# Transformer layer with gated delta-rule and HGRN mixing, feed-forward and PLE

A Trainium2 kernel in raw Bass, and a series of changes to it. Each change is traced through the code, then its result is given.

The layer runs as a sequence of stages, each of which opens an `nc.Block()` with one instruction stream per engine; semaphores raised by `then_inc` and awaited by `wait_ge` order the streams. `stage_gdn_scan` and `stage_hgrn_scan` walk the 1024 tokens in `Fori(0, NT)`, eight chunks of 128 tokens with four heads, and carry a `state` tile in SBUF from chunk to chunk. In both, the vector engine stages the chunk and merges levels with `copy_predicated`, the tensor engine fills PSUM banks with transposes and matmuls, and the scalar engine takes exponentials and evacuates results; the HGRN scan also uses GpSimd for the `ql` products. Inside the chunk loops a threshold is a multiple of the chunk index `c` plus a constant, so each awaited semaphore must gain a fixed count per chunk. Before predicated copies, `alone` adds 1 to a semaphore called `passed`.

## The inputs

The reference program's inputs, by name, type and shape:

~~~text
x: float32 [1, 1024, 1024]
p: float32 [1, 1, 1024, 256]
mix_norm_pre: float32 [1, 1024]
mix_norm_post: float32 [1, 1024]
w_in: float32 [1, 1024, 4104]
hgrn_lb_logits: float32 [2, 512]
hgrn_out_norm: float32 [1, 128]
gdn_conv: float32 [1, 4, 1536]
gdn_a_log: float32 [1, 4]
gdn_dt_bias: float32 [1, 4]
gdn_out_norm: float32 [1, 128]
w_out: float32 [1, 1024, 1024]
ffn_norm_pre: float32 [1, 1024]
ffn_norm_post: float32 [1, 1024]
w_up: float32 [1, 1024, 5632]
ffn_conv: float32 [1, 3, 5632]
w_down: float32 [1, 2816, 1024]
w_ple: float32 [1, 256, 1024]
w_ple_gate: float32 [1, 1024, 1024]
ple_norm_post: float32 [1, 1024]
~~~

## The kernel

This version passes the check below. Parts that the changes do not touch are left out, as marked.

~~~python
from contextlib import ExitStack
import numpy as np
import concourse.bass as bass
from concourse import mybir
F32 = mybir.dt.float32
F32R = mybir.dt.float32r
U32 = mybir.dt.uint32
ALU = mybir.AluOpType
ACT = mybir.ActivationFunctionType
P = 128
SEQ = 1024
DM = 1024
HD = 128
NH = 4
DG = NH * HD
DIN = 8 * DG + 2 * NH
DFF = 2816
DPLE = 256
EPS = 1e-6
NT = SEQ // P
KT = DM // P
FT = DFF // P
GK, FK = 4, 3
LEVELS = 7
HALF = SEQ // 2
BANK = 512
C_MIXPRE = 0
C_FFNPRE = C_MIXPRE + KT
C_HNORM = C_FFNPRE + KT
C_GNORM = C_HNORM + 1
C_LB = C_GNORM + 1
C_GCONV = C_LB + 2 * NH
C_FCONV = C_GCONV + GK * 3 * NH
N_ROWS = C_FCONV
N_COLS = C_FCONV + FK * 2 * FT
class Kit:
    def __init__(self, nc, ctx):
        self.nc, self.ctx = nc, ctx
        self.psum = ctx.enter_context(nc.psum_tensor("psum", [P, 8, BANK], F32))
        c = lambda name, shape: ctx.enter_context(nc.sbuf_tensor(name, shape, F32))
# ... lines 41 to 48 left out
        self.lb = c("lb", [P, 2 * NH])
        self.sems = []
    def sem(self, name):
        self.sems.append(self.nc.alloc_semaphore(name))
        return self.sems[-1]
    def recycle(self):
        self.nc.clear_and_free_semaphores(self.sems)
        self.nc.all_engine_barrier()
        self.sems = []
def alone(eng, passed):
    eng.sem_inc(passed, 1)
def over_heads(ap):
    return ap.unsqueeze(1).broadcast_to([P, NH, ap.shape[1]])
def over_tokens(ap, n=P):
    return ap.unsqueeze(2).broadcast_to([P, ap.shape[1], n])
def heads(ap):
    return ap.rearrange("p (h t) -> p h t", h=NH)
def stage_setup(k, params):
    nc = k.nc
    made, loaded, turned, kept, soft = (k.sem("setup_" + n) for n in ("made", "loaded", "turned", "kept", "soft"))
    with ExitStack() as tmp:
        rows = tmp.enter_context(nc.sbuf_tensor("param_rows", [P, P], F32))
        frows = tmp.enter_context(nc.sbuf_tensor("ffn_conv_rows", [P, 2, P], F32))
        sm = tmp.enter_context(nc.sbuf_tensor("bound_work", [P, 6, NH], F32))
        half = FK * 2 * FT // 2
        with nc.Block() as block:
# ... lines 75 to 91 left out
            def _(pool):
                step = 0
                def kept_step(ins):
                    ins.then_inc(made, 1)
                    pool.wait_ge(made, step)
                for t, v in ((k.ident, 0.0), (k.ones, 1.0), (k.tri, 1.0), (k.future, 0.0), (k.mask, 0.0), (k.maskT, 0.0)):
                    step += 1
# ... lines 99 to 102 left out
                for lv in range(LEVELS):
                    m = 1 << lv
                    for t, side in ((k.mask, 1), (k.maskT, 0)):
# ... lines 106 to 109 left out
                        pool.memset(v, 1.0).then_inc(made, 1)
                pool.wait_ge(made, step)
                step += 1
                kept_step(pool.affine_select(out=k.ident[:], in_=k.ident[:], pattern=[[-1, P]],
# ... lines 114 to 135 left out
            def _(pe):
                pe.wait_ge(made, 8 + 2 * LEVELS + 1)
                pe.wait_ge(loaded, 128)
                pe.transpose(k.psum[:, 0, 0:N_ROWS], rows[0:N_ROWS, :], k.ident[0:N_ROWS, 0:N_ROWS]).then_inc(turned, 1)
                for i in range(2):
                    pe.transpose(k.psum[:, 1 + i, 0:half], frows[0:half, i, :],
                                 k.ident[0:half, 0:half]).then_inc(turned, 1)
            @block.vector
            def _(dve):
                dve.wait_ge(turned, 3)
                dve.tensor_copy(k.cols[:, 0:N_ROWS], k.psum[:, 0, 0:N_ROWS]).then_inc(kept, 1)
                for i in range(2):
# ... lines 148 to 164 left out
            def _(act):
                act.wait_ge(kept, 5)
                act.activation(sm[:, 3:5, :], sm[:, 1:3, :], ACT.Exp).then_inc(soft, 1)
def stage_rms(k, name, src, tiles, dst):
    nc = k.nc
    n = len(tiles)
    squared, rooted, inverted = (k.sem(name + s) for s in ("_squared", "_rooted", "_inverted"))
    with ExitStack() as tmp:
        stat = tmp.enter_context(nc.sbuf_tensor(name + "_stat", [P, 3, NT], F32))
        junk = tmp.enter_context(nc.sbuf_tensor(name + "_junk", [P, DM], F32))
        with nc.Block() as block:
            @block.scalar
            def _(act):
                for i, t in enumerate(tiles):
                    if i:
                        act.wait_ge(squared, i)
                    act.activation(junk[:], src[:, t, :], ACT.Square, accum_out=stat[:, 0, i:i + 1]).then_inc(squared, 1)
                act.wait_ge(squared, n)
                act.activation(stat[:, 1, 0:n], stat[:, 0, 0:n], ACT.Sqrt, bias=k.eps[:, 0:1],
                               scale=1.0 / DM).then_inc(rooted, 1)
            @block.vector
            def _(dve):
                dve.wait_ge(rooted, 1)
                dve.reciprocal(stat[:, 2, 0:n], stat[:, 1, 0:n]).then_inc(inverted, 1)
                dve.wait_ge(inverted, 1)
                for i, t in enumerate(tiles):
                    dve.tensor_scalar(dst[:, i, :], src[:, t, :], stat[:, 2, i:i + 1], None, ALU.mult)
# ... lines 192 to 197 left out
        def _(pe):
            for j, (kt, q) in enumerate(quads):
                if j >= 8:
                    pe.wait_ge(rest, j - 7)
                for i in range(4):
                    ins = pe.transpose(k.psum[:, j % 8, i * P:(i + 1) * P],
                                       src[:, tiles[4 * q + i], kt * P:(kt + 1) * P], k.ident[:])
                ins.then_inc(turned, 1)
        @block.scalar
        def _(act):
            for j, (kt, q) in enumerate(quads):
                act.wait_ge(turned, j + 1)
                s = scale(kt)
                act.activation(hi[:, kt, q * BANK:(q + 1) * BANK], k.psum[:, j % 8, :], ACT.Copy,
                               scale=1.0 if s is None else s).then_inc(rounded, 1)
        @block.vector
        def _(dve):
            for j, (kt, q) in enumerate(quads):
                dve.wait_ge(rounded, j + 1)
                s = scale(kt)
                dve.scalar_tensor_tensor(out=lo[:, kt, q * BANK:(q + 1) * BANK], in0=k.psum[:, j % 8, :],
                                         scalar=1.0 if s is None else s,
                                         in1=hi[:, kt, q * BANK:(q + 1) * BANK].bitcast(F32),
                                         op0=ALU.mult, op1=ALU.subtract).then_inc(rest, 1)
def stage_natural(k, name, hi, lo, t_tiles, n_k, weight, width, groups, take):
# ... lines 223 to 225 left out
    RING = 2
# ... lines 227 to 229 left out
    with ExitStack() as tmp:
        raw = tmp.enter_context(nc.sbuf_tensor(name + "_raw", [P, RING, width], F32))
        whi = tmp.enter_context(nc.sbuf_tensor(name + "_whi", [P, RING, width], F32R))
        wlo = tmp.enter_context(nc.sbuf_tensor(name + "_wlo", [P, RING, width], F32R))
        with nc.Block() as block:
            @block.sync
            def _(sp):
                for j, (g, kt) in enumerate(slabs):
                    if j >= RING:
                        sp.wait_ge(rest, j - RING + 1)
                    sp.dma_start(raw[:, j % RING, :], weight(g, kt)).then_inc(arrived[j % RING], 16)
# ... lines 241 to 255 left out
            def _(dve):
                for j in range(len(slabs)):
                    dve.wait_ge(rounded, j + 1)
                    dve.tensor_tensor(wlo[:, j % RING, :], raw[:, j % RING, :],
                                      whi[:, j % RING, :].bitcast(F32), ALU.subtract).then_inc(rest, 1)
# ... lines 261 to 275 left out
class Turned:
    def __init__(self, k, name, tmp, hi, lo, halves, pairs, weight):
# ... lines 278 to 282 left out
        self.raw = tmp.enter_context(nc.sbuf_tensor(name + "_raw", [P, 2, KT, P], F32))
        self.whi = [tmp.enter_context(nc.sbuf_tensor(f"{name}_whi{u}", [P, KT, P], F32R)) for u in range(2)]
        self.wlo = [tmp.enter_context(nc.sbuf_tensor(f"{name}_wlo{u}", [P, KT, P], F32R)) for u in range(2)]
# ... lines 286 to 304 left out
    def bank(self, u, half):
        return self.k.psum[:, u * self.halves + half, :]
# ... lines 307 to 330 left out
def slab(w, rows, at):
    return w[0:rows, bass.ds(at, P)].rearrange("(kt p) c -> p kt c", p=P)
def stage_gdn_project(k, hi, lo, w_in, qkv):
    nc = k.nc
    freed, tapped, smooth = k.sem("gconv_freed"), k.sem("gconv_tapped"), k.sem("gconv_smooth")
    with ExitStack() as tmp:
# ... lines 337 to 339 left out
        line = [tmp.enter_context(nc.sbuf_tensor(f"gconv_line{u}", [P, pad + SEQ], F32)) for u in range(2)]
        acc = [tmp.enter_context(nc.sbuf_tensor(f"gconv_acc{u}", [P, SEQ], F32)) for u in range(2)]
        with nc.Block() as block:
            @block.sync
            def _(sp):
                g.load(sp)
            @block.tensor
            def _(pe):
                g.multiply(pe)
# ... lines 349 to 385 left out
def stage_gdn_gates(k, hi, lo, w_in, a_log, dt_bias, small):
# ... lines 387 to 389 left out
    NG = 2 * NH
    with ExitStack() as tmp:
        t = lambda name, shape, dt=F32: tmp.enter_context(nc.sbuf_tensor(name, shape, dt))
# ... lines 393 to 397 left out
        with nc.Block() as block:
            @block.sync
            def _(sp):
                sp.dma_start(raw[:], slab(w_in, DM, DIN - P)).then_inc(s_in, 16)
                sp.dma_start(par[:, 0, :], a_log.partition_broadcast(P)).then_inc(s_in, 16)
                sp.dma_start(par[:, 1, :], dt_bias.partition_broadcast(P)).then_inc(s_in, 16)
            @block.scalar
            def _(act):
# ... lines 406 to 411 left out
                act.wait_ge(s_dve, 3)
                act.activation(z[:, 2], z[:, 1], ACT.Exp, scale=-1.0).then_inc(s_act, 1)
                act.activation(z[:, 7, 0, :], par[:, 0, :], ACT.Exp).then_inc(s_act, 1)
                act.wait_ge(s_act, 2)
                act.activation(z[:, 3], z[:, 2], ACT.Ln, bias=1.0).then_inc(s_act, 1)
                act.activation(small[:, 1], col[:, :, NH:NG], ACT.Sigmoid).then_inc(s_act, 1)
                act.wait_ge(s_dve, 10)
                act.activation(z[:, 4], small[:, 0], ACT.Exp).then_inc(s_act, 1)
                act.activation(small[:, 3], z[:, 6], ACT.Exp)
                act.activation(small[:, 4], z[:, 5], ACT.Exp)
# ... lines 422 to 464 left out
def stage_gdn_normalise(k, qkv):
    nc = k.nc
    s_sq, s_sum, s_log, s_exp, s_use = (k.sem("len_" + n) for n in ("sq", "sum", "log", "exp", "use"))
    with ExitStack() as tmp:
        sq = tmp.enter_context(nc.sbuf_tensor("len_sq", [P, 2, SEQ], F32))
        r = tmp.enter_context(nc.sbuf_tensor("len_r", [P, 2 * NH, SEQ], F32))
        n = 2 * NH
        with nc.Block() as block:
            @block.vector
            def _(dve):
                for m in range(n):
                    if m >= 2:
                        dve.wait_ge(s_sum, 2 * (m - 1))
                    dve.tensor_tensor(sq[:, m % 2, :], qkv[:, m, :], qkv[:, m, :], ALU.mult).then_inc(s_sq, 1)
                for m in range(n):
                    dve.wait_ge(s_exp, m + 1)
                    dve.tensor_tensor(qkv[:, m, :], qkv[:, m, :], r[:, m, :], ALU.mult)
            @block.tensor
            def _(pe):
                for m in range(n):
                    pe.wait_ge(s_sq, m + 1)
                    for half in range(2):
                        b = 2 * m + half
                        if b >= 8:
                            pe.wait_ge(s_log, b - 7)
                        pe.matmul(k.psum[:, b % 8, :], k.ones[:], sq[:, m % 2, half * BANK:(half + 1) * BANK],
                                  start=True, stop=True).then_inc(s_sum, 1)
            @block.scalar
            def _(act):
                for b in range(2 * n):
                    m, half = b // 2, b % 2
                    act.wait_ge(s_sum, b + 1)
                    is_q = m < NH
                    act.activation(r[:, m, half * BANK:(half + 1) * BANK], k.psum[:, b % 8, :], ACT.Ln,
                                   scale=float(HD) if is_q else 1.0,
                                   bias=k.eps[:, 1:2] if is_q else k.eps[:, 0:1]).then_inc(s_log, 1)
                act.wait_ge(s_log, 2 * n)
                for m in range(n):
                    act.activation(r[:, m, :], r[:, m, :], ACT.Exp, scale=-0.5).then_inc(s_exp, 1)
def stage_gdn_scan(k, qkv, small, o, ssq):
    nc = k.nc
    names = ("staged", "spread", "grams", "natural", "shifted", "decay", "masked", "eg", "lt", "prep", "seed",
             "y", "yout", "dd", "grown", "uw", "uwout", "ws", "vnew", "outs", "delta", "state", "oout", "step", "passed")
    s = {n: k.sem("gscan_" + n) for n in names}
    with ExitStack() as tmp:
        t = lambda name, n=DG: tmp.enter_context(nc.sbuf_tensor("gscan_" + name, [P, n], F32))
        kc, qc, vc, egb, dec, decb, lt, at, qd, x, xt, y = (
            t(n) for n in ("kc", "qc", "vc", "egb", "dec", "decb", "lt", "at", "qd", "x", "xt", "y"))
        kw, kd, vb, state = (t(n) for n in ("kw", "kd", "vb", "state"))
        u, w, vn = y, egb, decb
        junk = t("junk", HD)
        sc = t("sc", 5 * NH)
        scol = sc[:].rearrange("p (j h) -> p j h", h=NH)
        ps = k.psum
        hs = lambda ap, h: ap[:, h * P:(h + 1) * P]
        both = lambda ap, p: ap[:, p * 2 * P:(p + 1) * 2 * P]
        pairs2 = lambda ap: ap.rearrange("p (h t) -> p h t", h=2)
        GROW = 2 * LEVELS
        with nc.Block() as block:
            @block.vector
            def _(dve):
                dve.memset(state[:], 0.0).then_inc(s["state"], NH)
                def chunk(c):
                    base = c * 4
                    def own(ins, n):
                        ins.then_inc(s["step"], 1)
                        dve.wait_ge(s["step"], base + n)
                    span = bass.ds(c * P, P)
                    dve.wait_ge(s["outs"], c)
                    dve.wait_ge(s["state"], (c + 1) * NH)
                    dve.tensor_copy(heads(qc[:]), qkv[:, 0:NH, span])
                    dve.tensor_copy(heads(kc[:]), qkv[:, NH:2 * NH, span])
                    dve.tensor_copy(heads(vc[:]), qkv[:, 2 * NH:3 * NH, span])
                    dve.tensor_copy(scol, small[:, :, bass.ds(c, 1), :].rearrange("p j o h -> p j (o h)")).then_inc(s["staged"], 1)
                    dve.wait_ge(s["spread"], c + 1)
                    own(dve.tensor_tensor(heads(dec[:]), heads(ps[:, 0, :]), over_tokens(scol[:, 0, :]), ALU.subtract), 1)
                    dve.tensor_tensor(heads(dec[:]), heads(dec[:]), over_heads(k.future[:]), ALU.add).then_inc(s["shifted"], 1)
                    dve.tensor_copy(heads(x[:]), over_heads(k.ident[:]))
                    dve.tensor_copy(heads(xt[:]), over_heads(k.ident[:])).then_inc(s["step"], 1)
                    dve.wait_ge(s["eg"], c + 1)
                    dve.tensor_tensor(qd[:], qc[:], egb[:], ALU.mult).then_inc(s["step"], 1)
                    dve.wait_ge(s["decay"], c + 1)
                    own(dve.tensor_tensor(decb[:], dec[:], ps[:, 1, :], ALU.mult), 4)
                    dve.wait_ge(s["grams"], c + 1)
                    dve.scalar_tensor_tensor(out=lt[:], in0=ps[:, 2, :], scalar=-1.0, in1=decb[:], op0=ALU.mult,
                                             op1=ALU.mult).then_inc(s["lt"], 1)
                    dve.tensor_tensor(at[:], ps[:, 3, :], dec[:], ALU.mult)
                    dve.wait_ge(s["natural"], c + 1)
                    dve.tensor_tensor(heads(kw[:]), heads(ps[:, 4, :]), over_tokens(scol[:, 2, :]), ALU.mult)
                    dve.tensor_tensor(heads(kd[:]), heads(ps[:, 4, :]), over_tokens(scol[:, 3, :]), ALU.mult)
                    dve.tensor_tensor(heads(vb[:]), heads(ps[:, 5, :]), over_tokens(scol[:, 1, :]), ALU.mult).then_inc(s["prep"], 1)
                    dve.wait_ge(s["lt"], c + 1)
                    for p in range(2):
                        alone(dve, s["passed"])
                        dve.copy_predicated(pairs2(both(xt, p)), k.mask[:, 0, :].bitcast(U32).unsqueeze(1).broadcast_to([P, 2, P]),
                                            pairs2(both(lt, p)))
                        dve.wait_ge(s["y"], c * GROW + p + 1)
                        alone(dve, s["passed"])
                        dve.copy_predicated(pairs2(both(x, p)), k.maskT[:, 0, :].bitcast(U32).unsqueeze(1).broadcast_to([P, 2, P]),
                                            pairs2(ps[:, 6 + p, 0:2 * P])).then_inc(s["grown"], 1)
                    for lv in range(1, LEVELS):
                        for p in range(2):
                            dve.wait_ge(s["dd"], c * (GROW - 2) + 2 * (lv - 1) + p + 1)
                            alone(dve, s["passed"])
                            if lv < LEVELS - 1:
                                dve.copy_predicated(pairs2(both(x, p)),
                                                    k.maskT[:, lv, :].bitcast(U32).unsqueeze(1).broadcast_to([P, 2, P]),
                                                    pairs2(ps[:, 4 + p, 0:2 * P]))
                            dve.copy_predicated(pairs2(both(xt, p)),
                                                k.mask[:, lv, :].bitcast(U32).unsqueeze(1).broadcast_to([P, 2, P]),
                                                pairs2(ps[:, 4 + p, 2 * P:4 * P])).then_inc(s["grown"], 1)
                    dve.wait_ge(s["uwout"], c + 1)
                    dve.wait_ge(s["ws"], c + 1)
                    dve.tensor_tensor(vn[:], u[:], ps[:, 2, :], ALU.subtract).then_inc(s["vnew"], 1)
                    dve.wait_ge(s["delta"], c + 1)
                    for h in range(NH):
                        dve.scalar_tensor_tensor(out=hs(state, h), in0=hs(state, h), scalar=scol[:, 4, h:h + 1],
                                                 in1=hs(ps[:, 4, :], h), op0=ALU.mult, op1=ALU.add).then_inc(s["state"], 1)
                with dve.Fori(0, NT) as c:
                    chunk(c)
            @block.scalar
            def _(act):
                def chunk(c):
                    act.wait_ge(s["ws"], c)
                    act.wait_ge(s["shifted"], c + 1)
                    act.activation(egb[:], ps[:, 0, :], ACT.Exp).then_inc(s["eg"], 1)
                    act.activation(dec[:], dec[:], ACT.Exp).then_inc(s["decay"], 1)
                    for lv in range(1, LEVELS):
                        for p in range(2):
                            act.wait_ge(s["y"], c * GROW + 2 * lv + p + 1)
                            act.activation(both(y, p), ps[:, 6 + p, 0:2 * P], ACT.Copy).then_inc(s["yout"], 1)
                    act.wait_ge(s["uw"], c + 1)
                    act.activation(w[:], ps[:, 1, :], ACT.Copy)
                    act.activation(u[:], ps[:, 0, :], ACT.Copy).then_inc(s["uwout"], 1)
                    act.wait_ge(s["outs"], c + 1)
                    act.activation(o[:, bass.ds(c, 1), :].rearrange("p o n -> p (o n)"), ps[:, 3, :], ACT.Copy)
                    for h in range(NH):
                        ins = act.activation(junk[:], hs(ps[:, 3, :], h), ACT.Square, accum_out=ssq[:, bass.ds(c * NH + h, 1)])
                        ins.then_inc(s["oout"], 1)
                        act.wait_ge(s["oout"], c * NH + h + 1)
                with act.Fori(0, NT) as c:
                    chunk(c)
            @block.tensor
            def _(pe):
                def chunk(c):
                    pe.wait_ge(s["staged"], c + 1)
                    pe.wait_ge(s["oout"], c * NH)
                    for h in range(NH):
                        pe.transpose(hs(ps[:, 0, :], h), scol[:, 0, h:h + 1].to_broadcast([P, P]), k.ident[:])
                    for h in range(NH):
                        ins = pe.transpose(hs(ps[:, 1, :], h), scol[:, 1, h:h + 1].to_broadcast([P, P]), k.ident[:])
                    ins.then_inc(s["spread"], 1)
                    for h in range(NH):
                        pe.matmul(hs(ps[:, 2, :], h), hs(kc, h), hs(kc, h), start=True, stop=True)
                        ins = pe.matmul(hs(ps[:, 3, :], h), hs(kc, h), hs(qc, h), start=True, stop=True)
                    ins.then_inc(s["grams"], 1)
                    for h in range(NH):
                        pe.transpose(hs(ps[:, 4, :], h), hs(kc, h), k.ident[:])
                        ins = pe.transpose(hs(ps[:, 5, :], h), hs(vc, h), k.ident[:])
                    ins.then_inc(s["natural"], 1)
                    pe.wait_ge(s["lt"], c + 1)
                    for lv in range(LEVELS):
                        for p in range(2):
                            if lv:
                                pe.wait_ge(s["grown"], c * GROW + 2 * (lv - 1) + p + 1)
                            for h in (2 * p, 2 * p + 1):
                                ins = pe.matmul(hs(ps[:, 6 + p, :], h - 2 * p), hs(lt, h), hs(x, h) if lv else k.ident[:], start=True, stop=True)
                            ins.then_inc(s["y"], 1)
                        if lv == 0:
                            pe.wait_ge(s["prep"], c + 1)
                            continue
                        for p in range(2):
                            pe.wait_ge(s["yout"], c * (GROW - 2) + 2 * (lv - 1) + p + 1)
                            for h in (2 * p, 2 * p + 1):
                                if lv < LEVELS - 1:
                                    pe.matmul(hs(ps[:, 4 + p, :], h - 2 * p), hs(xt, h), hs(y, h), start=True, stop=True)
                                ins = pe.matmul(hs(ps[:, 4 + p, :], h - 2 * p + 2), hs(y, h), hs(xt, h), start=True, stop=True)
                            ins.then_inc(s["dd"], 1)
                    pe.wait_ge(s["grown"], (c + 1) * GROW)
                    for h in range(NH):
                        pe.matmul(hs(ps[:, 0, :], h), hs(xt, h), hs(vb, h), start=True, stop=True)
                        ins = pe.matmul(hs(ps[:, 1, :], h), hs(kw, h), hs(xt, h), start=True, stop=True)
                    ins.then_inc(s["uw"], 1)
                    pe.wait_ge(s["uwout"], c + 1)
                    pe.wait_ge(s["state"], (c + 1) * NH)
                    for h in range(NH):
                        ins = pe.matmul(hs(ps[:, 2, :], h), hs(w, h), hs(state, h), start=True, stop=True)
                    ins.then_inc(s["ws"], 1)
                    pe.wait_ge(s["vnew"], c + 1)
                    for h in range(NH):
                        pe.matmul(hs(ps[:, 3, :], h), hs(qd, h), hs(state, h), start=True, stop=False)
                        ins = pe.matmul(hs(ps[:, 3, :], h), hs(at, h), hs(vn, h), start=False, stop=True)
                    ins.then_inc(s["outs"], 1)
                    for h in range(NH):
                        ins = pe.matmul(hs(ps[:, 4, :], h), hs(kd, h), hs(vn, h), start=True, stop=True)
                    ins.then_inc(s["delta"], 1)
                with pe.Fori(0, NT) as c:
                    chunk(c)
def stage_gate_outputs(k, name, o, ssq, mix, at):
    nc = k.nc
    rooted, inverted = k.sem(name + "_rooted"), k.sem(name + "_inverted")
    with ExitStack() as tmp:
        r = tmp.enter_context(nc.sbuf_tensor(name + "_r", [P, 2, NT * NH], F32))
        with nc.Block() as block:
            @block.scalar
            def _(act):
                act.activation(r[:, 0, :], ssq[:], ACT.Sqrt, bias=k.eps[:, 0:1], scale=1.0 / HD).then_inc(rooted, 1)
            @block.vector
            def _(dve):
                dve.wait_ge(rooted, 1)
                dve.reciprocal(r[:, 1, :], r[:, 0, :]).then_inc(inverted, 1)
                dve.wait_ge(inverted, 1)
                for c in range(NT):
                    for h in range(NH):
                        dst = mix[:, c, at + h * P:at + (h + 1) * P]
                        dve.scalar_tensor_tensor(out=dst, in0=o[:, c, h * P:(h + 1) * P],
                                                 scalar=r[:, 1, c * NH + h:c * NH + h + 1], in1=dst,
                                                 op0=ALU.mult, op1=ALU.mult)
# ... lines 683 to 689 left out
                def _(sp):
                    g.load(sp)
                @block.tensor
                def _(pe):
                    g.multiply(pe)
                @block.scalar
                def _(act):
                    g.round(act, 0, 0, first=True)
                    g.round(act, 0, 1, first=True)
                    def pair(i, more):
                        for u in range(2):
                            for half in range(2):
                                act.wait_ge(g.summed, (2 * i + u) * 2 + half + 1)
                                act.activation(dst[:, bass.ds(2 * i + u, 1), half * BANK:(half + 1) * BANK]
                                               .rearrange("p o t -> p (o t)"), g.bank(u, half), func).then_inc(g.taken, 1)
                            if more:
                                g.round(act, i + 1, u)
                    g.each_pair(act, pair)
                @block.vector
                def _(dve):
                    for i in range(NH // 2):
                        for u in range(2):
                            g.remainder(dve, i, u)
def stage_hgrn_decay(k, f, kk, b):
    nc = k.nc
    bounded, logged = k.sem("hdecay_bounded"), k.sem("hdecay_logged")
    with ExitStack() as tmp:
        keep = tmp.enter_context(nc.sbuf_tensor("hdecay_keep", [P, SEQ], F32))
# ... lines 718 to 731 left out
                    dve.tensor_tensor_scan(b[:, h, :], keep[:], f[:, h, :], 0.0, ALU.mult, ALU.add)
            @block.scalar
            def _(act):
                for h in range(NH):
                    act.wait_ge(bounded, NH + 3 + h)
                    act.activation(f[:, h, :], f[:, h, :], ACT.Ln).then_inc(logged, 1)
def stage_hgrn_scan(k, q, kk, b, v, o, ssq):
    nc = k.nc
    names = ("staged", "late", "early", "expd", "qs", "ks", "level", "placed", "edge", "edged", "qkd",
             "turned", "natural", "outs", "delta", "state", "oout", "passed", "zero")
    s = {n: k.sem("hscan_" + n) for n in names}
    with ExitStack() as tmp:
        t = lambda name, n=DG: tmp.enter_context(nc.sbuf_tensor("hscan_" + name, [P, n], F32))
        bc, kc, qc, vc, sc, qd, kdt, kd, state, e0, e1 = (
            t(n) for n in ("bc", "kc", "qc", "vc", "sc", "qd", "kdt", "kd", "state", "e0", "e1"))
        ed = [t(f"ed{i}") for i in range(2)]
        ql = [t(f"ql{i}") for i in range(LEVELS)]
        kl = [t(f"kl{i}") for i in range(LEVELS)]
        junk = t("junk", HD)
# ... lines 751 to 758 left out
        with nc.Block() as block:
            @block.vector
            def _(dve):
                dve.memset(state[:], 0.0).then_inc(s["state"], NH)
                for i in range(LEVELS):
                    dve.memset(ql[i][:], 0.0)
                    dve.memset(kl[i][:], 0.0)
                dve.memset(sc[:], 0.0).then_inc(s["zero"], 1)
                dve.wait_ge(s["zero"], 1)
                def chunk(c):
                    span = bass.ds(c * P, P)
                    dve.wait_ge(s["delta"], c)
                    dve.wait_ge(s["placed"], c * (LEVELS + 1))
                    dve.tensor_copy(heads(bc[:]), b[:, :, span])
                    dve.tensor_copy(heads(qc[:]), q[:, :, span])
                    dve.tensor_copy(heads(kc[:]), kk[:, :, span])
                    dve.tensor_copy(vc[:], v[:, bass.ds(c, 1), :].rearrange("p o n -> p (o n)")).then_inc(s["staged"], 1)
                    dve.wait_ge(s["staged"], c + 1)
                    dve.tensor_tensor(heads(e1[:]), heads(bc[:])[:, :, P - 1:P].broadcast_to([P, NH, P]),
                                      heads(bc[:]), ALU.subtract).then_inc(s["edge"], 1)
                    def differences(lv):
                        m = 1 << lv
                        if lv >= 2:
                            dve.wait_ge(s["qs"], c * LEVELS + lv - 1)
                            dve.wait_ge(s["ks"], c * LEVELS + lv - 1)
                        dve.tensor_tensor(half(ed[lv % 2], m, 1), half(bc, m, 1), middle(m), ALU.subtract)
                        dve.tensor_tensor(half(ed[lv % 2], m, 0), middle(m), half(bc, m, 0), ALU.subtract).then_inc(s["late"], 1)
                    def place(lv, mask):
                        dve.wait_ge(s["level"], c * (LEVELS + 1) + lv + 1)
                        dve.wait_ge(s["placed"], c * (LEVELS + 1) + lv)
                        alone(dve, s["passed"])
                        dve.copy_predicated(heads(sc[:]), over_heads(mask.bitcast(U32)),
                                            heads(ps[:, lv % 4, :])).then_inc(s["placed"], 1)
                    differences(0)
                    differences(1)
                    dve.wait_ge(s["edged"], c + 1)
                    dve.tensor_tensor(qd[:], qc[:], e0[:], ALU.mult)
                    dve.tensor_tensor(kdt[:], kc[:], e1[:], ALU.mult).then_inc(s["qkd"], 1)
                    for lv in range(LEVELS):
                        m = 1 << lv
                        dve.wait_ge(s["expd"], c * LEVELS + lv + 1)
                        dve.tensor_tensor(half(kl[lv], m, 0), half(kc, m, 0), half(ed[lv % 2], m, 0), ALU.mult).then_inc(s["ks"], 1)
                        if lv + 2 < LEVELS:
                            differences(lv + 2)
                        if lv:
                            place(lv - 1, k.mask[:, lv - 1, :])
                    place(LEVELS - 1, k.mask[:, LEVELS - 1, :])
                    place(LEVELS, k.ident[:])
                    dve.wait_ge(s["delta"], c + 1)
                    for h in range(NH):
                        dve.scalar_tensor_tensor(out=hs(state, h), in0=hs(state, h), scalar=elast[:, h:h + 1],
                                                 in1=hs(ps[:, 6, :], h), op0=ALU.mult, op1=ALU.add).then_inc(s["state"], 1)
                with dve.Fori(0, NT) as c:
                    chunk(c)
            @block.gpsimd
            def _(pool):
                pool.wait_ge(s["zero"], 1)
                def chunk(c):
                    pool.wait_ge(s["staged"], c + 1)
                    for lv in range(LEVELS):
                        m = 1 << lv
                        pool.wait_ge(s["expd"], c * LEVELS + lv + 1)
                        pool.tensor_tensor(half(ql[lv], m, 1), half(qc, m, 1), half(ed[lv % 2], m, 1), ALU.mult).then_inc(s["qs"], 1)
                with pool.Fori(0, NT) as c:
                    chunk(c)
            @block.scalar
            def _(act):
                def chunk(c):
                    act.wait_ge(s["edge"], c + 1)
                    act.wait_ge(s["state"], (c + 1) * NH)
                    act.activation(e0[:], bc[:], ACT.Exp)
                    act.activation(elast[:], heads(bc[:])[:, :, P - 1], ACT.Exp)
                    act.activation(e1[:], e1[:], ACT.Exp).then_inc(s["edged"], 1)
                    for lv in range(LEVELS):
                        act.wait_ge(s["late"], c * LEVELS + lv + 1)
                        act.activation(ed[lv % 2][:], ed[lv % 2][:], ACT.Exp).then_inc(s["expd"], 1)
                    act.wait_ge(s["turned"], c + 1)
                    act.activation(kd[:], ps[:, 4, :], ACT.Copy).then_inc(s["natural"], 1)
                    act.wait_ge(s["outs"], c + 1)
                    act.activation(o[:, bass.ds(c, 1), :].rearrange("p o n -> p (o n)"), ps[:, 5, :], ACT.Copy)
                    for h in range(NH):
                        act.activation(junk[:], hs(ps[:, 5, :], h), ACT.Square,
                                       accum_out=ssq[:, bass.ds(c * NH + h, 1)]).then_inc(s["oout"], 1)
                        act.wait_ge(s["oout"], c * NH + h + 1)
                with act.Fori(0, NT) as c:
                    chunk(c)
            @block.tensor
            def _(pe):
                def chunk(c):
                    pe.wait_ge(s["qkd"], c + 1)
                    for h in range(NH):
                        ins = pe.transpose(hs(ps[:, 4, :], h), hs(kdt, h), k.ident[:])
                    ins.then_inc(s["turned"], 1)
                    for lv in range(LEVELS + 1):
                        if lv < LEVELS:
                            pe.wait_ge(s["qs"], c * LEVELS + lv + 1)
                            pe.wait_ge(s["ks"], c * LEVELS + lv + 1)
                        if lv >= 4:
                            pe.wait_ge(s["placed"], c * (LEVELS + 1) + lv - 3)
                        for h in range(NH):
                            a, bq = (kl[lv], ql[lv]) if lv < LEVELS else (kc, qc)
                            ins = pe.matmul(hs(ps[:, lv % 4, :], h), hs(a, h), hs(bq, h), start=True, stop=True)
                        ins.then_inc(s["level"], 1)
                    pe.wait_ge(s["placed"], (c + 1) * (LEVELS + 1))
                    pe.wait_ge(s["natural"], c + 1)
                    pe.wait_ge(s["oout"], c * NH)
                    for h in range(NH):
                        pe.matmul(hs(ps[:, 5, :], h), hs(qd, h), hs(state, h), start=True, stop=False)
                        ins = pe.matmul(hs(ps[:, 5, :], h), hs(sc, h), hs(vc, h), start=False, stop=True)
                    ins.then_inc(s["outs"], 1)
                    for h in range(NH):
                        ins = pe.matmul(hs(ps[:, 6, :], h), hs(kd, h), hs(vc, h), start=True, stop=True)
                    ins.then_inc(s["delta"], 1)
                with pe.Fori(0, NT) as c:
                    chunk(c)
def stage_add_normed(k, name, x, tiles, y, weight_row, out=None):
# ... lines 875 to 878 left out
    with ExitStack() as tmp:
        stat = tmp.enter_context(nc.sbuf_tensor(name + "_stat", [P, 3, NT], F32))
        junk = tmp.enter_context(nc.sbuf_tensor(name + "_junk", [P, DM], F32))
        wrow = tmp.enter_context(nc.sbuf_tensor(name + "_w", [P, DM], F32))
        with nc.Block() as block:
            @block.sync
            def _(sp):
                sp.dma_start(wrow[:], weight_row.partition_broadcast(P)).then_inc(loaded, 16)
                if out is not None:
                    for i, t in enumerate(tiles):
                        sp.wait_ge(added, i + 1)
                        sp.dma_start(out[t * P:(t + 1) * P, :], x[:, t, :]).then_inc(stored, 16)
                    sp.wait_ge(stored, 16 * n)
            @block.scalar
            def _(act):
                for i in range(n):
                    if i:
                        act.wait_ge(squared, i)
                    act.activation(junk[:], y[:, i, :], ACT.Square, accum_out=stat[:, 0, i:i + 1]).then_inc(squared, 1)
                act.wait_ge(squared, n)
                act.activation(stat[:, 1, 0:n], stat[:, 0, 0:n], ACT.Sqrt, bias=k.eps[:, 0:1],
                               scale=1.0 / DM).then_inc(rooted, 1)
# ... lines 901 to 914 left out
def stage_ffn_up(k, name, part, hi, lo, w_up, halo, ghi, glo):
# ... lines 916 to 919 left out
    with ExitStack() as tmp:
        g = Turned(k, name, tmp, hi, lo, 1, FT, lambda i, u: slab(w_up, DM, i * P + u * DFF))
        line = [tmp.enter_context(nc.sbuf_tensor(f"{name}_line{u}", [P, pad + HALF], F32)) for u in range(2)]
        acc = [tmp.enter_context(nc.sbuf_tensor(f"{name}_acc{u}", [P, HALF], F32)) for u in range(2)]
        act_out = tmp.enter_context(nc.sbuf_tensor(name + "_silu", [P, HALF], F32))
        with nc.Block() as block:
            @block.sync
            def _(sp):
                g.load(sp)
            @block.tensor
            def _(pe):
                g.multiply(pe)
# ... lines 932 to 986 left out
def build(nc, a, out):
    w_in, w_up, w_down, w_out = a["w_in"][0], a["w_up"][0], a["w_down"][0], a["w_out"][0]
    x_rows = a["x"][0].rearrange("(t p) d -> p t d", p=P)
    with ExitStack() as ctx:
# ... lines 991 to 996 left out
                def _(sp):
                    for t in range(n):
                        sp.dma_start(dst[:, t, :], src[:, t, :]).then_inc(s, 16)
                    sp.wait_ge(s, 16 * n)
        with ExitStack() as mixing:
            mix = mixing.enter_context(nc.sbuf_tensor("mix", [P, NT, DM], F32))
            with ExitStack() as heads_on:
                big = heads_on.enter_context(nc.sbuf_tensor("big", [P, 3 * NH, SEQ], F32))
                with ExitStack() as first:
                    hi = first.enter_context(nc.sbuf_tensor("h_hi", [P, KT, SEQ], F32R))
                    lo = first.enter_context(nc.sbuf_tensor("h_lo", [P, KT, SEQ], F32R))
# ... lines 1008 to 1015 left out
                    with ExitStack() as gdn:
                        small = gdn.enter_context(nc.sbuf_tensor("gdn_small", [P, 5, NT, NH], F32))
                        ssq = gdn.enter_context(nc.sbuf_tensor("gdn_ssq", [P, NT * NH], F32))
                        stage_gdn_gates(k, hi, lo, w_in, a["gdn_a_log"][0], a["gdn_dt_bias"][0], small)
                        stage_gdn_normalise(k, big)
                        og = gdn.enter_context(nc.sbuf_tensor("gdn_o", [P, NT, DG], F32))
# ... lines 1022 to 1030 left out
                kk = heads_on.enter_context(nc.sbuf_tensor("hgrn_k", [P, NH, SEQ], F32))
                b = heads_on.enter_context(nc.sbuf_tensor("hgrn_b", [P, NH, SEQ], F32))
                oh = heads_on.enter_context(nc.sbuf_tensor("hgrn_o", [P, NT, DG], F32))
                hssq = heads_on.enter_context(nc.sbuf_tensor("hgrn_ssq", [P, NT * NH], F32))
# ... lines 1035 to 1038 left out
            with ExitStack() as outp:
                mhi = outp.enter_context(nc.sbuf_tensor("m_hi", [P, KT, SEQ], F32R))
                mlo = outp.enter_context(nc.sbuf_tensor("m_lo", [P, KT, SEQ], F32R))
                stage_turn(k, "mturn", mix, list(range(NT)), mhi, mlo,
                           lambda kt: k.cols[:, C_HNORM:C_HNORM + 1] if kt < NH else k.cols[:, C_GNORM:C_GNORM + 1])
                y = outp.enter_context(nc.sbuf_tensor("mix_y", [P, NT, DM], F32))
# ... lines 1045 to 1050 left out
            halo = mixing.enter_context(nc.sbuf_tensor("ffn_halo", [P, 2 * FT, FK - 1], F32))
            for part in range(2):
                k.recycle()
                tiles = list(range(part * 4, part * 4 + 4))
                with ExitStack() as ffn:
                    fhi = ffn.enter_context(nc.sbuf_tensor(f"f_hi{part}", [P, KT, HALF], F32R))
                    flo = ffn.enter_context(nc.sbuf_tensor(f"f_lo{part}", [P, KT, HALF], F32R))
                    with ExitStack() as tmp:
                        xn = tmp.enter_context(nc.sbuf_tensor(f"f_xn{part}", [P, 4, DM], F32))
# ... lines 1060 to 1062 left out
                    ghi = ffn.enter_context(nc.sbuf_tensor(f"g_hi{part}", [P, FT, HALF], F32R))
                    glo = ffn.enter_context(nc.sbuf_tensor(f"g_lo{part}", [P, FT, HALF], F32R))
                    stage_ffn_up(k, f"up{part}", part, fhi, flo, w_up, halo, ghi, glo)
                    fy = ffn.enter_context(nc.sbuf_tensor(f"f_y{part}", [P, 4, DM], F32))
# ... lines 1067 to 1071 left out
            with ExitStack() as ple:
                s = lambda name, shape, dt=F32: ple.enter_context(nc.sbuf_tensor(name, shape, dt))
# ... lines 1074 to 1089 left out
                        def _(dve):
                            for t in range(NT):
                                half = e[:, t, g2 * BANK:(g2 + 1) * BANK]
                                dve.tensor_tensor(half, half, pv[:, t, :], ALU.mult)
                stage_add_normed(k, "plepost", x, list(range(NT)), e, a["ple_norm_post"][0], out=out[0])
_INS = ["x", "p", "mix_norm_pre", "mix_norm_post", "w_in", "hgrn_lb_logits", "hgrn_out_norm", "gdn_conv",
        "gdn_a_log", "gdn_dt_bias", "gdn_out_norm", "w_out", "ffn_norm_pre", "ffn_norm_post", "w_up", "ffn_conv",
        "w_down", "w_ple", "w_ple_gate", "ple_norm_post"]
def kernel(**inputs):
# ... lines 1099 to 1102 left out
    for name in _INS:
        v = np.ascontiguousarray(inputs[name])
        arrays["in_" + name] = v
        args[name] = nc.dram_tensor("in_" + name, v.shape, mybir.dt.from_np(v.dtype), kind="ExternalInput").ap()
    out = nc.dram_tensor("out", (1, SEQ, DM), F32, kind="ExternalOutput").ap()
# ... lines 1108 to 1111 left out
~~~

## The check

Each version is built for the chip and then run in the instruction-level simulator with its race detector on. The run must end, and the outputs must be finite and agree with the reference within bounds. A version can fail by a data race (a PSUM bank conflict among them), a semaphore race, a deadlock, NaN or inf, wrong values, a read of memory that it has not written, or a refusal by the build. The simulator fills memory that was never written with NaN and refuses most reads of bytes that still belong to an earlier tile.

## Change 1, to the kernel above

~~~diff
--- before.py
+++ after.py
@@ -55,8 +55,6 @@
         self.nc.clear_and_free_semaphores(self.sems)
         self.nc.all_engine_barrier()
         self.sems = []
-def alone(eng, passed):
-    eng.sem_inc(passed, 1)
 def over_heads(ap):
     return ap.unsqueeze(1).broadcast_to([P, NH, ap.shape[1]])
 def over_tokens(ap, n=P):
@@ -504,7 +502,7 @@
 def stage_gdn_scan(k, qkv, small, o, ssq):
     nc = k.nc
     names = ("staged", "spread", "grams", "natural", "shifted", "decay", "masked", "eg", "lt", "prep", "seed",
-             "y", "yout", "dd", "grown", "uw", "uwout", "ws", "vnew", "outs", "delta", "state", "oout", "step", "passed")
+             "y", "yout", "dd", "grown", "uw", "uwout", "ws", "vnew", "outs", "delta", "state", "oout", "step")
     s = {n: k.sem("gscan_" + n) for n in names}
     with ExitStack() as tmp:
         t = lambda name, n=DG: tmp.enter_context(nc.sbuf_tensor("gscan_" + name, [P, n], F32))
@@ -555,17 +553,14 @@
                     dve.tensor_tensor(heads(vb[:]), heads(ps[:, 5, :]), over_tokens(scol[:, 1, :]), ALU.mult).then_inc(s["prep"], 1)
                     dve.wait_ge(s["lt"], c + 1)
                     for p in range(2):
-                        alone(dve, s["passed"])
                         dve.copy_predicated(pairs2(both(xt, p)), k.mask[:, 0, :].bitcast(U32).unsqueeze(1).broadcast_to([P, 2, P]),
                                             pairs2(both(lt, p)))
                         dve.wait_ge(s["y"], c * GROW + p + 1)
-                        alone(dve, s["passed"])
                         dve.copy_predicated(pairs2(both(x, p)), k.maskT[:, 0, :].bitcast(U32).unsqueeze(1).broadcast_to([P, 2, P]),
                                             pairs2(ps[:, 6 + p, 0:2 * P])).then_inc(s["grown"], 1)
                     for lv in range(1, LEVELS):
                         for p in range(2):
                             dve.wait_ge(s["dd"], c * (GROW - 2) + 2 * (lv - 1) + p + 1)
-                            alone(dve, s["passed"])
                             if lv < LEVELS - 1:
                                 dve.copy_predicated(pairs2(both(x, p)),
                                                     k.maskT[:, lv, :].bitcast(U32).unsqueeze(1).broadcast_to([P, 2, P]),
@@ -738,7 +733,7 @@
 def stage_hgrn_scan(k, q, kk, b, v, o, ssq):
     nc = k.nc
     names = ("staged", "late", "early", "expd", "qs", "ks", "level", "placed", "edge", "edged", "qkd",
-             "turned", "natural", "outs", "delta", "state", "oout", "passed", "zero")
+             "turned", "natural", "outs", "delta", "state", "oout", "step", "zero")
     s = {n: k.sem("hscan_" + n) for n in names}
     with ExitStack() as tmp:
         t = lambda name, n=DG: tmp.enter_context(nc.sbuf_tensor("hscan_" + name, [P, n], F32))
@@ -768,7 +763,6 @@
                 def chunk(c):
                     span = bass.ds(c * P, P)
                     dve.wait_ge(s["delta"], c)
-                    dve.wait_ge(s["placed"], c * (LEVELS + 1))
                     dve.tensor_copy(heads(bc[:]), b[:, :, span])
                     dve.tensor_copy(heads(qc[:]), q[:, :, span])
                     dve.tensor_copy(heads(kc[:]), kk[:, :, span])
@@ -786,7 +780,6 @@
                     def place(lv, mask):
                         dve.wait_ge(s["level"], c * (LEVELS + 1) + lv + 1)
                         dve.wait_ge(s["placed"], c * (LEVELS + 1) + lv)
-                        alone(dve, s["passed"])
                         dve.copy_predicated(heads(sc[:]), over_heads(mask.bitcast(U32)),
                                             heads(ps[:, lv % 4, :])).then_inc(s["placed"], 1)
                     differences(0)
~~~

The change removes `alone` with all its calls, renames or drops the `passed` semaphores, and deletes the `s["placed"]` wait that opens each `stage_hgrn_scan` chunk. Two things are to be checked: whether `s["delta"]` alone orders the refill of `bc`, `qc`, `kc` and `vc` after their last readers, and whether the remaining waits order each `copy_predicated` after the writers of its operands.

Chunk `c` of `stage_hgrn_scan` now opens with `dve.wait_ge(s["delta"], c)`. PE raises `delta` on its last matmul over `vc`; the Trainium skill, "TensorE: Matmul & The Clock Gate", states that matmuls complete in program order, so its reads of `kc`, `qc` and `vc` are over. Before them PE waited for `qs` and `ks` of all seven levels, which cover GpSimd's reads of `qc` and DVE's of `kc`, and for `qkd`, which follows `edged` and so ACT's reads of `bc`. The reads of `bc` in `differences` precede `late`, then `expd`, then `ks`. PE also waited for `placed` at `(c + 1) * (LEVELS + 1)`, so `delta` at `c` implies the deleted condition.

In `place`, `level` orders the matmul into `ps[:, lv % 4, :]`, and `placed` at `c * (LEVELS + 1) + lv` orders the previous write of `sc`. In `stage_gdn_scan`, `step` at `base + 4` covers the identity copies, `lt` covers the source tile `lt`, and `y` covers banks 6 and 7. `dd` follows PE's wait on `grown` of the level before. The removed increments ordered none of these, so every operand is still ordered.

Verdict: it passes the check.

Result: the version passed the check.

## Change 2, on top of change 1

~~~diff
--- before.py
+++ after.py
@@ -523,7 +523,7 @@
             def _(dve):
                 dve.memset(state[:], 0.0).then_inc(s["state"], NH)
                 def chunk(c):
-                    base = c * 4
+                    base = c * 8
                     def own(ins, n):
                         ins.then_inc(s["step"], 1)
                         dve.wait_ge(s["step"], base + n)
@@ -763,6 +763,7 @@
                 def chunk(c):
                     span = bass.ds(c * P, P)
                     dve.wait_ge(s["delta"], c)
+                    dve.wait_ge(s["placed"], c * (LEVELS + 1))
                     dve.tensor_copy(heads(bc[:]), b[:, :, span])
                     dve.tensor_copy(heads(qc[:]), q[:, :, span])
                     dve.tensor_copy(heads(kc[:]), kk[:, :, span])
~~~

The change sets `base` in `stage_gdn_scan` to `c * 8` instead of `c * 4` and puts the `s["placed"]` wait back at the start of each `stage_hgrn_scan` chunk. Two things are to be checked: whether the increments of `s["step"]` in one chunk match the stride of `base`, and whether `s["placed"]` reaches `c * (LEVELS + 1)` before chunk `c` starts.

One chunk of `stage_gdn_scan` adds to `s["step"]` four times: `own` on `dec`, the identity copy into `xt`, the multiply into `qd`, and `own` on `decb`. The count is therefore 4 when chunk 1 starts, while `base` there is 8. In chunk 0 the thresholds 1 and 4 are met. In chunk 1 the first `own` asks for 9; its own increment makes 5, and the other three stand behind this wait on the same engine. The stride does not match.

In `stage_hgrn_scan`, PE waits for `placed` at `(c + 1) * (LEVELS + 1)` before the matmuls that raise `delta`. Once `dve.wait_ge(s["delta"], c)` has passed, `placed` is already `c * 8`, and chunk 0 asks for 0. The restored wait holds nothing up.

So DVE parks in chunk 1 after the subtraction into `dec`, and `s["shifted"]` stays at 1. ACT waits for `shifted` at 2. PE sees `staged` at 2, issues its transposes and Gram matmuls, and waits for `s["lt"]` at 2, which lies behind DVE's wait. Neither adds to `step`, and the program deadlocks.

Verdict: it deadlocks.

Result: the version deadlocked.

~~~text
DeadlockException: Deadlock detected!
simulate(): machine quiescent with 28 timeline(s) still parked — deadlock:
  core 0 I-1818: parked on SemWait { wait: SyncWait { sync_type: semaphore, id: 164, ant_name: Some("gscan_step"), wait_mode: sem_ge_reg, wait_value: None, wait_reg: Some("DVE_tmp_1815") }, receive_overhead_ns: 7 }
  core 0 I-1819: parked on DeviceAcquire { device: Engine { engine: DVE, component: WAIT_STAGE }, role: OTHER, parts: DeviceParts { mask: 65535, mode: 0 } }
  core 0 I-1820: parked on DeviceAcquire { device: Engine { engine: DVE, component: WAIT_STAGE }, role: OTHER, parts: DeviceParts { mask: 65535, mode: 0 } }
  core 0 I-1822: parked on DeviceAcquire { device: Engine { engine: DVE, component: WAIT_STAGE }, role: OTHER, parts: DeviceParts { mask: 65535, mode: 0 } }
[cut]
~~~

## Change 3, on top of change 1

~~~diff
--- before.py
+++ after.py
@@ -575,14 +575,16 @@
                     for h in range(NH):
                         dve.scalar_tensor_tensor(out=hs(state, h), in0=hs(state, h), scalar=scol[:, 4, h:h + 1],
                                                  in1=hs(ps[:, 4, :], h), op0=ALU.mult, op1=ALU.add).then_inc(s["state"], 1)
+                    dve.wait_ge(s["state"], c * NH + 2 * NH)
+                    dve.memset(junk[:, 0:1], 0.0).then_inc(s["step"], 4)
                 with dve.Fori(0, NT) as c:
                     chunk(c)
             @block.scalar
             def _(act):
                 def chunk(c):
-                    act.wait_ge(s["ws"], c)
+                    act.wait_ge(s["spread"], c + 1)
+                    act.activation(egb[:], ps[:, 0, :], ACT.Exp).then_inc(s["eg"], 1)
                     act.wait_ge(s["shifted"], c + 1)
-                    act.activation(egb[:], ps[:, 0, :], ACT.Exp).then_inc(s["eg"], 1)
                     act.activation(dec[:], dec[:], ACT.Exp).then_inc(s["decay"], 1)
                     for lv in range(1, LEVELS):
                         for p in range(2):
@@ -763,6 +765,7 @@
                 def chunk(c):
                     span = bass.ds(c * P, P)
                     dve.wait_ge(s["delta"], c)
+                    dve.wait_ge(s["placed"], c * (LEVELS + 1))
                     dve.tensor_copy(heads(bc[:]), b[:, :, span])
                     dve.tensor_copy(heads(qc[:]), q[:, :, span])
                     dve.tensor_copy(heads(kc[:]), kk[:, :, span])
~~~

The change ends each `stage_gdn_scan` chunk with a `junk` memset that adds 4 to `s["step"]`, computes `egb` after `s["spread"]`, and restores the `s["placed"]` wait in `stage_hgrn_scan`. Two things are to be checked: whether `own`'s thresholds on `s["step"]` still imply that the awaited instruction has finished, and whether the memset is ordered against the scalar engine's `Square` writes to `junk`.

With the memset a chunk adds 8 to `s["step"]`, while `base = c * 4` is unchanged. After chunk 0 the count is 8, and chunk 1's `own` calls ask for 5 and 8. Both waits pass before the instruction they follow has finished, so the thresholds fail from chunk 1 on.

DVE reaches the memset through `delta` and `state`; ACT starts its `Square` writes to `junk` after `outs`. No DVE line waits for `oout`, so the two writers are unordered at the end of chunk 0.

A third place is met before either. `act.activation(egb[:], ps[:, 0, :], ACT.Exp)` now follows only `s["spread"]` at `c + 1`. DVE's `own` subtraction reads `heads(ps[:, 0, :])` after that same count. The version it starts from held ACT behind `shifted`, which DVE raises after `own` has waited. Now one PE increment releases both reads of bank 0 over all 128 partitions. The Trainium skill, "PSUM — Partial Sum Buffer", counts two engines on one bank and quadrant as a collision, reads included. These are each engine's first PSUM reads in chunk 0, so the race appears there, and the chip can raise `PSUM_COLLISION` too.

Verdict: it fails with a data race.

Result: the version failed with a data race.

~~~text
PsumBankConflict: PSUM bank conflict (core 0): Activation READ(psum) and the earlier DVE READ(psum) both use PSUM bank 0, partitions 0-31, and nothing orders them: the earlier instruction is DVE instruction #148 and engine Activation is only synchronized with DVE instructions through #147. Two engines may not access one 2048-byte PSUM bank within the same 32-partition quadrant at the same time, reads included and whether or not their bytes overlap (here partitions 0-127 on DVE and 0-127 on Activation): the bank is one single-ported RAM per partition and the hardware does not arbitrate. On trn2 the NEFF runs to completion and NRT reports TRAINIUM_NC_ERROR_TYPE_PSUM_COLLISION (NRT_EXEC_COMPLETED_WITH_ERR, code 1004), a colliding read can return corrupted data and a colliding Activation or DVE write is mostly dropped; measured for every pairing of a PE write, an Activation read or write and a DVE read or write in one block, clean across quadrants and across banks. Order the two with a semaphore wait, or put them on different banks. (neuron-cc's scheduler fences such pairs, in a pass concourse does not run; Tile serializes the accesses to each PSUM bank.)
[cut]
~~~
